# A change to a kernel

A Trainium2 kernel in raw Bass. Each change is traced through the code before it is run; then its result is given, and at the end why.

## The inputs

From the reference program:

~~~python
D_MODEL = 1024
BATCH = 1
SEQ = 256
DEPTH = 1
MEM_LEN = 256
N_BRANCH = 3
MIX_W = D_MODEL // 2
CONV_K = 3
SB_HEADS = 8
SB_HEAD_DIM = MIX_W // SB_HEADS
SB_BLOCK = 128
RET_HEADS = 4
RET_HEAD_DIM = MIX_W // RET_HEADS
RET_CHUNK = 128
XA_HEADS = 4
XA_HEAD_DIM = D_MODEL // XA_HEADS
D_FF = 4 * D_MODEL
ROPE_BASE = 10000.0
EPS = 1e-6
SPLIT_POINTS = tuple(MIX_W * i for i in range(1, 11))
IN_COLS = 10 * MIX_W + N_BRANCH * D_MODEL
DEPTH_2 = 2
N_A_LAYERS = DEPTH_2 // 2
N_B_LAYERS = DEPTH_2 - N_A_LAYERS
DN_ALPHA = (2 * DEPTH_2) ** 0.25
DN_BETA = (8 * DEPTH_2) ** -0.25
SSD_EXPAND = 2
SSD_D_INNER = SSD_EXPAND * D_MODEL
SSD_HEAD_DIM = 64
SSD_N_HEADS = SSD_D_INNER // SSD_HEAD_DIM
SSD_N_GROUPS = 8
SSD_HEADS_PER_GROUP = SSD_N_HEADS // SSD_N_GROUPS
SSD_D_STATE = 128
SSD_CONV = 4
SSD_CHUNK = 128
SSD_GN = SSD_N_GROUPS * SSD_D_STATE
SSD_CONV_DIM = SSD_D_INNER + 2 * SSD_GN
SSD_IN_DIM = 2 * SSD_D_INNER + 2 * SSD_GN + SSD_N_HEADS
SSD_DT_MIN = 0.001
def setup_inputs(seed=0):
    out = dict(first_inputs(seed))
    for name, value in second_inputs(seed + 1).items():
        if name != "x":
            out[name + "_2"] = value
    return out
def setup_inputs(seed=0):
    import zlib
    import numpy as np
    out = dict(_drawn_inputs(seed))
    spreads = {}
    factors = {'b_gate': 8.0,
     'conv_b': 5.17,
     'ret_norm_g': 8.0,
     'norm_xa_g': 8.0,
     'norm_mem_g': 8.0,
     'norm_mlp_g': 3.18,
     'ssd_conv_b_2': 5.761,
     'ssd_D_2': 3.034,
     'ssd_norm_g_2': 7.69,
     'kv_norm_g_2': 8.0,
     'q_norm_g_2': 8.0,
     'ffn_conv_b_2': 6.644}
    for name, (base, spread) in spreads.items():
        noise = np.random.default_rng([zlib.crc32(name.encode()), seed]).standard_normal(out[name].shape)
        drawn = base * np.exp(spread * noise) if base else spread * noise
        out[name] = __import__('jax').numpy.asarray(drawn.astype(out[name].dtype))
    for name, factor in factors.items():
        out[name] = (out[name] * factor).astype(out[name].dtype)
    return out
~~~

## The kernel

This version passes the check below. Parts that the changes do not touch are left out, as marked.

~~~python
import math
from contextlib import ExitStack
import concourse.bass as bass
import numpy as np
from concourse import mybir
F32 = mybir.dt.float32
F32R = mybir.dt.float32r
I32 = mybir.dt.int32
ALU = mybir.AluOpType
ACT = mybir.ActivationFunctionType
AX_X = mybir.AxisListType.X
P = 128
T = 256
NT = T // P
D = 1024
KD = D // P
MIX = D // 2
SB_HEADS, SB_DIM = 8, 64
RET_HEADS, RET_DIM = 4, 128
# ... lines 20 to 22 left out
SSD_HEADS, SSD_P, SSD_GROUPS = 32, 64, 8
# ... lines 24 to 28 left out
ALPHA = 4 ** 0.25
# ... lines 30 to 32 left out
G_MLP, G_SSD, G_MIX = 552, 560, 576
UNIT = 2048
# ... lines 35 to 40 stand in the diff
def ssd_steps():
    steps = [("none", 0)] * SSD_PER_UNIT
# ... lines 43 to 48 left out
    steps += [("tail", SSD_HEADS), ("mean", 3), ("none", 0), ("scale", 3)]
    steps += [("none", 0)] * (SSD_PER_UNIT * (SSD_UNITS - 2) - 3 - len(steps)) + [("yT", 6), ("yT", 7), ("none", 0)]
    return steps + [("none", 0)] * (SSD_PER_UNIT * 2)
SSD_STEPS = ssd_steps()
def scores_after(n):
    what, h = SSD_STEPS[n + 1] if n + 1 < len(SSD_STEPS) else ("none", 0)
# ... lines 55 to 67 left out
def constants():
# ... lines 69 to 80 left out
    for h in range(RET_HEADS):
        rel = np.arange(T)[None, :] - i[:, None]
        decay = np.where(rel >= 0, np.exp(np.maximum(rel, 0) * gamma[h]), 0.0) * RET_DIM ** -0.5
# ... lines 84 to 93 left out
class Plan:
    def __init__(self):
        self.units, self.at = [], {}
        self.drains, self.fills = [0] * 8, [0] * 8
        self.use = {}
        self.turn, self.summed = 0, 0
    def unit(self, key, w, k0, kt, c0, n):
        assert key not in self.at, key
        self.at[key] = len(self.units)
        self.units.append((w.rearrange("(k p) n -> p k n", p=P)[:, k0:k0 + kt, c0:c0 + n], kt, n))
    def gemm(self, key, unit, bank=None):
# ... lines 105 to 107 left out
        self.use[key] = (bank, self.drains[bank], ("unit", self.at[unit]))
# ... lines 109 to 111 left out
        self.use[key] = (bank, self.drains[bank], ("fill", self.fills[bank]))
# ... lines 113 to 115 left out
        bank, self.turn = self.turn, (self.turn + 1) % 4
# ... lines 117 to 119 left out
        self.use[key] = (bank, self.drains[bank], (signal, value))
# ... lines 121 to 150 left out
def plan(w):
# ... lines 152 to 155 left out
    SQ, SK, SV, RET, CB, CC, CH, GATE = (MIX * j for j in (3, 4, 5, 6, 0, 1, 2, 10))
# ... lines 157 to 215 left out
    p.turn = 0
# ... lines 217 to 237 left out
    p.turn = 0
# ... lines 239 to 249 left out
    for what, g in MLP_ORDER:
        (mlp_up if what == "up" else mlp_down)(g)
    p.sums_by_tile("mlp", [("down", MLP_GROUPS - 1)], (4, 5, 6, 7))
    p.tile_transposes("h4", (4, 5, 6, 7))
    w_ssd = w["ssd_in_proj_2"][0]
    p.turn = 2
    for i, kt in enumerate(LEAD_K):
# ... lines 257 to 276 left out
    for u in range(SSD_UNITS):
# ... lines 278 to 282 left out
        for n in range(SSD_PER_UNIT * u, SSD_PER_UNIT * (u + 1)):
            what, h = SSD_STEPS[n]
# ... lines 285 to 295 left out
    p.sums_by_tile("so", [("so", 3, c) for c in range(2)], (6, 7, 4, 5))
    def ffn(layer, name, sum_banks, first_banks):
# ... lines 298 to 319 left out
        for what, g in FFN_ORDER:
            (ffn_up if what == "up" else ffn_down)(g)
        p.sums_by_tile(("ffn", layer), [("fd", layer, FFN_GROUPS - 1)], (4, 5, 6, 7))
# ... lines 323 to 378 left out
    p.sums_by_tile("ao", [("ao", 1, c) for c in range(2)], (0, 1, 2, 3))
    ffn(1, "h7", (0, 1, 2, 3), (6, 7))
    return p
def build(nc, w, out):
    plan_ = plan(w)
    use, at, units = plan_.use, plan_.at, plan_.units
    ctx = ExitStack()
    with ctx:
        def sb(name, shape, dt=F32):
            return ctx.enter_context(nc.sbuf_tensor(name, shape, dt))
        def sem(name):
            return ctx.enter_context(nc.semaphore(name))
# ... lines 391 to 396 left out
        r_hi, r_lo = sb("r_hi", [P, KD, T], F32R), sb("r_lo", [P, KD, T], F32R)
# ... lines 398 to 402 left out
        xn = sb("xn", [P, NT, D])
# ... lines 404 to 411 left out
        dtv, dta, dtb = (sb(n, [P, NT, SSD_HEADS]) for n in ("dtv", "dta", "dtb"))
# ... lines 413 to 465 left out
        dec = [rows[:, 1, T * b:T * b + T] for b in range(4)] + [room(14336 + T * b, T) for b in range(2)]
        after = dec0[:, 0:P]
        x_end = [dec0[:, 0:T], room(14848, T)]
        cbT = [dec0[:, T:TRI], room(15104, P)]
        to_end, since = negcum[:, 0, 1, :], negcum[:, 1, 1, :]
        log_dt, to_exp = dtv, dtb
        knT, vmN, qnT = room(0, 8, T), room(2048, NT, D), room(4096, 8, T)
        cqN, ckvN = room(6144, NT, Q_RANK), room(6912, NT, KV_RANK + ROPE)
        qrN, qrot = room(7552, NT, MIX), room(8576, NT, MIX)
        qrT, krT, krN = room(9600, 4, T), room(6144, 2, T), room(10880, NT, P)
# ... lines 476 to 480 left out
        psum = ctx.enter_context(nc.psum_tensor("psum", [P, 8, 512], F32))
        bank = [psum[:, i, :] for i in range(8)]
        landed = [sem(f"landed{i}") for i in range(SLOTS)]
        hi_split, lo_split = sem("hi_split"), sem("lo_split")
        hi_begun = sem("hi_begun")
        unit_used = sem("unit_used")
        bank_summed = sem("bank_summed")
        filled = [sem(f"filled{i}") for i in range(8)]
        drained = [sem(f"drained{i}") for i in range(8)]
        x_in = [sem(f"x_in{t}") for t in range(NT)]
        ident_in = sem("ident_in")
        cst_in, cst_a_in, pv_in = sem("cst_in"), sem("cst_a_in"), sem("pv_in")
        mem_in, small_in, pos_in = sem("mem_in"), sem("small_in"), sem("pos_in")
        row_in = [sem(f"row_in{s}") for s in range(2)]
        act_step, dve_step = sem("act_step"), sem("dve_step")
        pool_step = sem("pool_step")
        x_hi = sem("x_hi")
        conv_lo, merged_lo, up_lo, f_lo, f_tap = (sem(n) for n in ("conv_lo", "merged_lo", "up_lo", "f_lo", "f_tap"))
        g_mix_in, squared = sem("g_mix_in"), sem("squared")
        x_scaled = [sem(f"x_scaled{t}") for t in range(NT)]
        first_in, first_hi, zeroed = sem("first_in"), sem("first_hi"), sem("zeroed")
        ms_ready, rstd_ready = sem("ms_ready"), sem("rstd_ready")
        normed = sem("normed")
        row_landed = [sem(f"row_landed{i}") for i in range(SSD_RING)]
        rows_stored, row_masked, s_exp = sem("rows_stored"), sem("row_masked"), sem("s_exp")
        sb_ln, sb_l_ready, sb_exp, sb_a_ready, sb_av = (sem(n) for n in ("sb_ln", "sb_l_ready", "sb_exp", "sb_a_ready", "sb_av"))
        q_rot, rg_sig, ret_out, merged_done = (sem(n) for n in ("q_rot", "rg_sig", "ret_out", "merged_done"))
# ... lines 508 to 514 stand in the diff
        s_conv, s_silu, xdt_ready, s_w, ssd_y, y_done = (sem(n) for n in ("s_conv", "s_silu", "xdt_ready", "s_w", "ssd_y", "y_done"))
        z_tanh, sk_zeroed = sem("z_tanh"), sem("sk_zeroed")
        lat_ready, q_roped, m_max, m_exp, m_p, m_o = (sem(n) for n in ("lat_ready", "q_roped", "m_max", "m_exp", "m_p", "m_o"))
        sin_arg, sin_done, stored = (sem(n) for n in ("sin_arg", "sin_done", "stored"))
# ... lines 519 to 521 left out
        def wait_bank(eng, key):
            b, _, (kind, n) = use[key]
            if kind == "unit":
                eng.wait_ge(unit_used, n + 1)
            elif kind == "fill":
                eng.wait_ge(filled[b], n + 1)
            else:
                eng.wait_ge({"sb_av": sb_av, "ssd_y": ssd_y, "m_o": m_o, "bank_summed": bank_summed}[kind], n)
            return bank[b]
# ... lines 531 to 538 left out
        def pair(b, n=2):
# ... lines 540 to 542 left out
        for u, (src, kt, n) in enumerate(units):
# ... lines 544 to 676 left out
        def _(act):
# ... lines 678 to 682 left out
            def chain(ins):
                mark(ins)
                act.wait_ge(act_step, steps[0])
# ... lines 686 to 693 left out
            def hi_half(i):
                _, kt, n = units[nxt[0]]
                s, c = nxt[0] % SLOTS, slice(kt * n // 2 * i, kt * n // 2 * (i + 1))
                act.wait_ge(landed[s], landings[nxt[0]])
                A(whi[s][:, c], raw[s][:, c], ACT.Copy).then_inc(hi_split if i else hi_begun, 1)
                nxt[0] += i
# ... lines 700 to 881 left out
                tile_part("h4", 0, c)
            hi()
            tile_part("h4", 1, 0)
            copy_bank(ftN[:, 0, 0:256], ("ft4", 0, 0), lambda b: b[:, 0:256])
            copy_bank(ftN[:, 0, 256:LEAD], ("ft4", 1, 0), lambda b: b[:, 0:LEAD - 256])
            tile_part("h4", 1, 1)
# ... lines 888 to 890 left out
            act.wait_ge(dt_sum, 1)
            chain(A(dtv[:, :, :], dtb[:, :, :], ACT.Abs))
            chain(A(dtv[:, :, :], dtv[:, :, :], ACT.Exp, scale=-1.0))
# ... lines 894 to 900 stand in the diff
            def ssd_silu(m):
# ... lines 902 to 904 left out
            def xs_copy(j):
                copy_bank(xsN[:, :, 256 * j:256 * j + 256], ("xsN", j), pair)
# ... lines 907 to 927 left out
            A(since, negcum[:, 1, 0, :], ACT.Exp, scale=-1.0).then_inc(factors_ready, 1)
            def copy_scores(g):
                b = wait_bank(act, ("CB", g))
                if g >= 2:
                    act.wait_ge(off_done, g - 1)
                A(cbT[g % 2], b[:, P:T], ACT.Copy).then_inc(cb_copied, 1)
# ... lines 934 to 939 left out
            def decay(h):
                act.wait_ge(row_masked, h + 1)
# ... lines 942 to 951 stand in the diff
            for u in range(SSD_UNITS):
                for n, (what, h) in enumerate(SSD_STEPS[SSD_PER_UNIT * u:SSD_PER_UNIT * (u + 1)]):
# ... lines 954 to 959 stand in the diff
                                key, c = ("zz", u // 2 - 1, t), MIX * (u // 2 - 1)
                                b = wait_bank(act, key)
                                A(szN[:, t, c:c + MIX], b[:, :], ACT.Tanh, scale=0.5).then_inc(z_tanh, 1)
                        if u < SSD_UNITS - 1:
                            hi_half(0)
                    if n == 3 and u < SSD_UNITS - 1:
                        hi_half(1)
# ... lines 967 to 982 stand in the diff
                            act.wait_ge(unit_used, at[("so", h // 2 - 2, 1)] + 1)
# ... lines 984 to 1013 left out
            def ffn(layer, name):
# ... lines 1015 to 1114 left out
        def _(dve):
# ... lines 1116 to 1121 left out
            def chain(ins):
                mark(ins)
                dve.wait_ge(dve_step, steps[0])
# ... lines 1125 to 1134 left out
            def lo_piece(i):
# ... lines 1136 to 1138 left out
                ins = V.tensor_tensor(wlo[s][:, c], raw[s][:, c], whi[s][:, c].bitcast(F32), ALU.subtract)
# ... lines 1140 to 1142 left out
            def lo_half(i):
                if nxt[0] < n_units:
# ... lines 1145 to 1150 left out
                    ins = V.tensor_tensor(wlo[s][:, c], raw[s][:, c], whi[s][:, c].bitcast(F32), ALU.subtract)
# ... lines 1152 to 1167 left out
            def scaled_part_bank(lo_, hi_, key, tile, col):
# ... lines 1169 to 1171 left out
                for ct in range(2):
                    ins = V.scalar_tensor_tensor(lo_[:, tile + ct, :], b[:, T * ct:T * ct + T], pv[:, col + ct:col + ct + 1],
# ... lines 1174 to 1178 left out
            def done(key):
                return drained[use[key][0]]
# ... lines 1181 to 1197 left out
            halves = (slice(0, 512), slice(512, D))
# ... lines 1199 to 1217 left out
            def residual(name, eps, rms, alpha=None, after_tile=None, scale=None):
                wide = use[name(0, 0)][2][0] == "bank_summed"
                order = [(c, t) for t in range(NT) for c in range(2)] if wide else [(c, t) for c in range(2) for t in range(NT)]
                for n, (c, t) in enumerate(order):
                    key = name(c, t)
                    b = wait_bank(dve, key)
                    x_ = xn[:, t, halves[c]]
                    if scale is not None:
                        V.scalar_tensor_tensor(x_, b[:, :], scale[:, t:t + 1], x_, ALU.mult, ALU.add).then_inc(done(key), 1)
                    elif alpha is None:
                        V.tensor_tensor(x_, x_, b[:, :], ALU.add).then_inc(done(key), 1)
                    else:
                        V.scalar_tensor_tensor(x_, x_, alpha, b[:, :], ALU.mult, ALU.add).then_inc(done(key), 1)
                    wait_drained(dve, key)
                    mark(V.bn_stats(bn[:, t, c, :], x_))
                    if c == 1:
                        dve.wait_ge(dve_step, steps[0])
                        mark(V.bn_aggr(mv[:, t, :], bn[:, t, 0:2, :]))
# ... lines 1236 to 1249 stand in the diff
                    mark(V.bn_aggr(mv[:, t, :], bn[:, t, 0:2, :]))
                    tile_inverse(t, RMS_EPS if rms else LN_EPS, rms)
                    power = powers[0]
                    def weigh(c):
                        key = name(c, t)
                        x_, b = xn[:, t, halves[c]], bank[use[key][0]][:, :]
                        if rms:
                            ins = V.tensor_tensor(x_, b, rows[:, 1, halves[c]], ALU.mult)
                        else:
                            ins = V.scalar_tensor_tensor(x_, b, mv[:, t, 0:1], rows[:, 0, halves[c]], ALU.subtract, ALU.mult)
                        ins.then_inc(done(key), 1)
                    def scale(c):
                        x_ = xn[:, t, halves[c]]
# ... lines 1263 to 1313 left out
            for i, half_rounded in enumerate((first_hi, hi_split)):
                dve.wait_ge(half_rounded, 1)
                c = slice(UNIT // 2 * i, UNIT // 2 * (i + 1))
                ins = V.tensor_tensor(wlo[0][:, c], raw[0][:, c], whi[0][:, c].bitcast(F32), ALU.subtract)
# ... lines 1318 to 1348 left out
            for k in range(14):
# ... lines 1350 to 1390 left out
                if k in (10, 11):
                    x_ = rN[k - 10]
# ... lines 1393 to 1512 left out
            def xa_sum(c, tiles):
                for t in tiles:
                    key, x_ = ("wxo", c, t), xn[:, t, halves[c]]
# ... lines 1516 to 1563 left out
            layer_norm(lambda c, t: ("mlp", c, t), 2, lo_name="h4", rms=True, piece=lo_piece)
# ... lines 1565 to 1568 left out
            dve.wait_ge(dve_step, steps[0])
            for t in range(NT):
# ... lines 1571 to 1578 stand in the diff
            lo()
            for m in range(16):
# ... lines 1581 to 1583 left out
                tile = 16 + 2 * BC_ORDER[m] if m < 8 else 2 * (m - 8)
                if m == 5:
                    b = wait_bank(dve, "cum")
                    sums = b[:, 0:2 * SSD_HEADS].rearrange("p (t h) -> p t h", t=NT)
                    dve.wait_ge(dt_log, 3)
                    V.tensor_tensor(to_end, b[:, 2 * SSD_HEADS:3 * SSD_HEADS], log_dt[:, 0, :], ALU.add)
                    V.tensor_tensor(to_exp[:, :, :], log_dt[:, :, :], sums, ALU.subtract)
                    V.tensor_scalar(negcum[:, :, 0, :], sums, -1.0, None, ALU.mult).then_inc(done("cum"), 1)
                if m == 7:
                    b = wait_bank(dve, "cumT")
                    V.tensor_scalar(crow[:, :], b[0:SSD_HEADS, 0:T], -1.0, None, ALU.mult).then_inc(done("cumT"), 1)
                wait_drained(dve, key)
                for tap in (2, 1, 0):
                    for ct in range(2):
                        y = scv[m % 2][:, ct, :]
                        ins = V.scalar_tensor_tensor(y, spad[m % 2][:, ct, tap:tap + T], pv[:, 32 * tap + tile + ct:32 * tap + tile + ct + 1],
# ... lines 1600 to 1626 left out
            def scale_off(g):
                dve.wait_ge(off_done, g + 1)
                y = bank[use[("y", g)][0]][:, T:2 * T].rearrange("p (h d) -> p h d", d=SSD_P)
                V.tensor_tensor(y, y, since[:, 4 * g:4 * g + 4].unsqueeze(2).to_broadcast([P, 4, SSD_P]), ALU.mult).then_inc(off_scaled, 1)
# ... lines 1631 to 1635 left out
            def gate(q):
                for g in range(2):
                    wait_drained(dve, ("y", 2 * q + g))
                for t in range(NT):
                    y = yN[q % 2][:, t, :]
                    wait_drained(dve, ("zz", q, t))
                    V.tensor_tensor(y, y, szN[:, t, MIX * q:MIX * q + MIX], ALU.mult).then_inc(y_gated, 1)
            def gate_half(q, g):
# ... lines 1644 to 1647 left out
                V.tensor_tensor(y, y, szN[:, :, MIX * q + 256 * g:MIX * q + 256 * g + 256], ALU.mult).then_inc(y_gated, 1)
            def group_means(q):
                dve.wait_ge(y_squared, 4 * q + 4)
# ... lines 1651 to 1656 stand in the diff
            last_norm = [what for what, _ in SSD_STEPS].index("tail") // SSD_PER_UNIT
            for u in range(SSD_UNITS):
# ... lines 1659 to 1664 stand in the diff
                        lo_half(1)
                    if n == 2 and u in (2, 4, 6, 8):
                        for t in range(NT):
# ... lines 1668 to 1670 left out
                            V.scalar_tensor_tensor(s, s, 1.0, bank[use[key][0]][:, :], ALU.add, ALU.mult).then_inc(done(key), 1)
                    q = h // 8
                    if what == "head":
# ... lines 1674 to 1688 stand in the diff
                            scale_to_end(1)
                        if h % 8 == 5 and q < 3:
# ... lines 1691 to 1698 left out
                    if what == "tail":
                        add_sums(7)
                        gate_half(3, 1)
                    if what == "mean":
                        power = group_means(h)
                        if h == 3:
                            wait_inverse(power)
                            for i in range(4):
# ... lines 1707 to 1712 stand in the diff
                if g in (0, FFN_GROUPS - 1):
                    wait_drained(dve, ("fu", layer, g, x))
# ... lines 1715 to 1717 left out
                for tap in (1, 0):
                    for ct in range(2):
# ... lines 1720 to 1722 left out
                        ins = V.scalar_tensor_tensor(y, fpad[g % 2][x][:, ct, tap:tap + T], pv[:, wcol:wcol + 1], y, ALU.mult, ALU.add)
# ... lines 1724 to 1731 left out
            def ffn_part(layer, g, base):
                s = slice(2 * (g % 4), 2 * (g % 4) + 2)
                dve.wait_ge(x_hi, base + g + 1)
                V.tensor_tensor(r_lo[:, s, :], fcv[g % 2][0], r_hi[:, s, :].bitcast(F32), ALU.subtract).then_inc(f_lo, 1)
            def ffn(layer):
                base = parts[0]
# ... lines 1738 to 1743 stand in the diff
                        ffn_taps(layer, g, x)
                    ffn_prod(layer, g)
# ... lines 1746 to 1749 left out
            def ffn_pads():
# ... lines 1751 to 1753 left out
                        steps[0] += 1
# ... lines 1755 to 1761 stand in the diff
            lo()
# ... lines 1763 to 1772 left out
            part(r_lo[:, 2, :], bank[use[("latq", 1)][0]][:, 0:T], r_hi[:, 2, :]).then_inc(done(("latq", 1)), 1)
# ... lines 1774 to 1840 left out
            lo()
# ... lines 1842 to 1858 stand in the diff
                    pe.wait_ge(drained[b], n)
# ... lines 1860 to 1869 stand in the diff
                return view(whi[u % SLOTS], kt, n), view(wlo[u % SLOTS], kt, n), kt, n
            def b_unit(u, x_hi_, x_lo_, outs, tile0=0, ready=None, between=None, filled_by=None):
                w_hi, w_lo, kt, n = weights(u)
                for c in range(n // P):
                    if c % 2 == 0:
                        b = outs(c // 2)
                    if between is not None:
                        between(c)
# ... lines 1878 to 1885 left out
                last.then_inc(unit_used, 1)
            def both(b, w_hi_k, w_lo_k, k, kt):
# ... lines 1888 to 1890 left out
                M(b[:, 0:T], w_lo_k, h_hi[:, k, :], start=False, stop=False)
                return M(b[:, :], w_hi_k, h_both[:, :, k, :], start=False, stop=k == kt - 1)
            def both_unit(u, keys, between=None):
                w_hi, w_lo, kt, _ = weights(u)
                for c in range(2):
                    b = claim(keys[c])
                    if between is not None:
                        between(c)
                    for k in range(kt):
# ... lines 1900 to 1906 stand in the diff
                        if ready is not None and t == 0:
                            ready(tile0 + k)
                        if between is not None and k % 2 == 0:
# ... lines 1910 to 1927 stand in the diff
            def last_two(us, x_hi_, x_lo_, tile0, banks, before):
                for t in range(NT):
                    for c in range(2):
                        w_hi, w_lo, kt, n = weights(us[c])
                        for k in range(kt):
# ... lines 1933 to 1941 stand in the diff
                            if (t, c) == (0, 0):
                                ready(i)
                            w_hi, w_lo, kt, _ = weights(us[i])
                            for k in range(kt):
# ... lines 1946 to 1952 stand in the diff
            def tile_transpose(name, t, c):
                halves_normed[0] += 1
                pe.wait_ge(normed, halves_normed[0])
                b = claim((name, t, c))
                for k in range(4):
                    last = nc.tensor.transpose(b[:, P * k:P * k + P], xn[:, t, P * (4 * c + k):P * (4 * c + k) + P], ident)
                last.then_inc(fill((name, t, c)), 1)
            def first_tile(name):
# ... lines 1961 to 1966 stand in the diff
                    for j in range(4):
                        if j % 2 == 0:
                            halves_normed[0] += 1
                            pe.wait_ge(normed, halves_normed[0])
                        b = claim((name, j)) if t == 0 else bank[use[(name, j)][0]]
# ... lines 1972 to 1979 left out
            def xT_ready(name):
                def ready(tile):
# ... lines 1982 to 2047 left out
            banks = [claim(("sv", t)) for t in range(NT)]
# ... lines 2049 to 2051 left out
            for k in range(14):
# ... lines 2053 to 2078 left out
                if k < 8:
                    if k % 2 == 0:
                        banks = [claim(("r", k // 2, t)) for t in range(NT)]
# ... lines 2082 to 2144 left out
            def quad(name, kchunks, x_hi_, x_lo_, tile_of, ready):
                banks = []
# ... lines 2147 to 2156 left out
            for c in range(2):
                if c == 1:
                    transpose_x("h2", hN)
                banks = [claim(("xv", c, t)) for t in range(NT)]
# ... lines 2161 to 2220 left out
            for c in range(2):
                a_unit(at[("wxo", 1, c)], h_hi, h_lo, 4, wxo[c], False, True, c == 1, ready=None if c else xo_ready,
                       between=first_half_raw if c else None)
# ... lines 2224 to 2245 left out
            def mlp_down(g):
                pe.wait_ge(up_lo, g + 1)
                wide_unit(at[("down", g)], r_hi, r_lo, 2 * (g % 3), mlp_banks, g == 0, False)
            mlp_up(0)
            mlp_up(1)
            mlp_banks = [[claim(("mlp", c, t)) for t in range(NT)] for c in range(2)]
            mlp_down(0)
            for what, g in MLP_ORDER[2:-2]:
# ... lines 2254 to 2260 stand in the diff
                        first.append(claim(first_key(t)))
                    wait_drained(pe, (name, t, c))
                    w_hi, w_lo, kt, n = weights(us[c])
                    ts = slice(P * t, P * t + P)
                    for k in range(kt):
                        if inside is not None and k == 3:
                            inside()
                        last = three(first[t][:, 0:n], h_hi[:, 4 * c + k, ts], h_lo[:, 4 * c + k, ts], w_hi[:, k, :], w_lo[:, k, :],
                                     (c, k) == (0, 0), (c, k) == (1, kt - 1))
                    if t == 1:
                        last.then_inc(unit_used, 1)
# ... lines 2272 to 2286 left out
                first, backs = [], []
# ... lines 2288 to 2295 left out
            def ssd_lead():
# ... lines 2297 to 2326 left out
                first, backs = [], []
                tile_transpose("h4", 0, 1)
# ... lines 2329 to 2331 left out
                half(0, 1, 1, lambda: tile_transpose("h4", 1, 0))
                tile_transpose("h4", 1, 1)
# ... lines 2334 to 2364 left out
            for j in range(8):
                b_unit(at[("xc", j)], h_hi, h_lo, one(("xc", j)),
                       between=(lambda c: xs_transpose(j - 2) if c == 1 else None) if j >= 2 else None)
            xs_transpose(6)
            y_bank, y_next, so_banks = [], [], []
# ... lines 2370 to 2391 left out
            def ssd_step(n):
                what, h = SSD_STEPS[n]
                if what == "head":
                    if h >= 2:
                        ssd_y_of(h - 2)
                    if h == 1 or h and h % 4 == 0:
                        ssd_off(h // 4)
                if what == "tail":
                    ssd_y_of(SSD_HEADS - 2)
                    ssd_y_of(SSD_HEADS - 1)
                if what == "yT":
                    q, j = h // 2, h % 2
                    pe.wait_ge(y_done, 4 * q + 4)
                    b = claim(("yT", h))
                    for ct in range(2):
                        for t in range(NT):
                            c = P * (2 * j + ct)
                            last = nc.tensor.transpose(b[:, T * ct + P * t:T * ct + P * t + P], yN[q % 2][:, t, c:c + P], ident)
                    last.then_inc(fill(("yT", h)), 1)
                if scores_after(n) is not None:
                    ssd_scores(scores_after(n))
            for u in range(SSD_UNITS):
                c, k = u // 2, u % 2
                if c < 4:
                    if k == 0:
                        banks = [claim(("zz", c, t)) for t in range(NT)]
# ... lines 2418 to 2420 left out
                else:
                    q = c - 4
                    if q == 0:
                        so_banks.append([claim(("so", k, t)) for t in range(NT)])
                    for j in range(2):
                        wait_drained(pe, ("yT", 2 * q + j))
                    if q == 3:
# ... lines 2428 to 2435 stand in the diff
                second_block = lead(name, [at[key] for key in keys], lambda t: ("ft", layer, t), keys)
                for what, g in FFN_ORDER:
                    if what == "up":
                        for x in range(2):
                            if g == FFN_GROUPS - 1:
                                b_unit(at[("fu", layer, g, x)], h_hi, h_lo, one(("fu", layer, g, x)))
                            else:
                                both_unit(at[("fu", layer, g, x)], [("fu", layer, g, x, c) for c in range(2)],
                                          between=second_block if (g, x) == (1, 0) else None)
                    elif g < FFN_GROUPS - 2:
# ... lines 2446 to 2455 stand in the diff
                    b = claim((name, j))
                    for ct, (src, tile) in enumerate(sources[2 * j:2 * j + 2]):
# ... lines 2458 to 2581 left out
            def mo_ready(tile):
                if tile % 2 == 0:
                    wait_drained(pe, ("mo", tile // 2 - 2))
            def attend_at(first):
                def between(n):
# ... lines 2587 to 2600 stand in the diff
         "ssd_conv_b_2", "ssd_dt_bias_2", "ssd_A_log_2", "ssd_D_2", "ssd_norm_g_2", "ssd_out_proj_2", "kv_down_proj_2", "kv_norm_g_2",
# ... lines 2602 to 2616 left out
~~~

## The check

Each version is built for the chip and then run in the instruction-level simulator with its race detector on. The run must end, and the outputs must be finite and agree with the reference within bounds. A version can fail by a data race, a semaphore race, a deadlock, NaN or inf, wrong values, a read of memory that it has not written, or a refusal by the build. The simulator fills memory that was never written with NaN and refuses most reads of bytes that still belong to an earlier tile.

## Change 1, to the kernel above

~~~diff
--- before.py
+++ after.py
@@ -35,6 +35,7 @@
 MLP_GROUPS = D_FF // 256
 FFN_GROUPS = FFN // 256
 SSD_UNITS, SSD_PER_UNIT = 16, 4
+RESIDUAL_FROM = 2
 SSD_RING = 6
 LEAD, LEAD_K = 2 * 256 + SSD_HEADS, (3, 3, 2)
 BC_ORDER = (6, 7, 0, 1, 2, 3, 4, 5)
@@ -508,7 +509,8 @@
         xa_max, xa_p, up_sq = sem("xa_max"), sem("xa_p"), sem("up_sq")
         f_conv, f_silu, f_prod, f_last = (sem(n) for n in ("f_conv", "f_silu", "f_prod", "f_last"))
         low_out = sem("low_out")
-        dt_sum, dt_log, dta_ready = sem("dt_sum"), sem("dt_log"), sem("dta_ready")
+        residual_in = sem("residual_in")
+        dt_sum, dt_log, dt_ready, dta_ready = sem("dt_sum"), sem("dt_log"), sem("dt_ready"), sem("dta_ready")
         y_gated, y_squared = sem("y_gated"), sem("y_squared")
         factors_ready, cb_copied, x_end_ready, off_done, off_scaled = (
             sem(n) for n in ("factors_ready", "cb_copied", "x_end_ready", "off_done", "off_scaled"))
@@ -894,7 +896,7 @@
             A(dtv[:, :, :], dtv[:, :, :], ACT.Ln, bias=1.0).then_inc(dt_log, 1)
             act.wait_ge(small_in, 96)
             A(expa[:, :], row_alog[:, :], ACT.Exp).then_inc(dt_log, 1)
-            act.wait_ge(dta_ready, 2)
+            act.wait_ge(dt_ready, 1)
             A(log_dt[:, :, :], dtv[:, :, :], ACT.Ln).then_inc(dt_log, 1)
             nc.scalar.preload_act_table_set("silu_and_others")
             hi()
@@ -942,10 +944,10 @@
                 d = dec[h % SSD_RING]
                 A(d[:, 0:P], d[:, 0:P], ACT.Exp, bias=to_exp[:, 0, h:h + 1])
                 A(d[:, P:T], d[:, P:T], ACT.Exp, bias=to_exp[:, 1, h:h + 1]).then_inc(s_exp, 1)
-            def sum_squares(q):
-                act.wait_ge(y_gated, 2 * q + 2)
+            def sum_squares(q, groups=(0, 1)):
+                act.wait_ge(y_gated, 2 * q + 1 if groups == (0,) else 2 * q + 2)
                 for t in range(NT):
-                    for g in range(2):
+                    for g in groups:
                         i, c = 2 * t + g, MIX * q + 256 * g
                         A(szN[:, t, c:c + 256], yN[q % 2][:, t, 256 * g:256 * g + 256], ACT.Square,
                           accum_out=msq[:, i:i + 1]).then_inc(y_squared, 1)
@@ -954,6 +956,7 @@
                     if (u, n) == (0, 0):
                         copy_scores(0)
                         decay(0)
+                        decay(1)
                     if n == 1:
                         if u in (2, 4, 6, 8):
                             for t in range(NT):
@@ -967,16 +970,18 @@
                     if what == "head":
                         if h and h % 4 == 0:
                             copy_scores(h // 4)
-                        if h > 0:
+                        if h > 1:
                             decay(h)
                         if h > 8 and h % 8 == 4:
                             group_norm(h // 8 - 1)
+                    if what == "tail":
+                        sum_squares(3, (0,))
                     if what == "mean":
-                        sum_squares(h)
+                        sum_squares(h, (1,) if h == 3 else (0, 1))
                     if what == "scale":
-                        for i in range(2):
-                            hi_half(i)
+                        hi_half(0)
                         group_norm(h)
+                        hi_half(1)
                     if what == "yT":
                         tile = 2 * (h % 4)
                         if h >= 4:
@@ -1236,14 +1241,17 @@
                         tile_inverse(t, eps, rms)
                         if after_tile is not None and t == 0:
                             after_tile()
-            def layer_norm(name, uses, alpha=ALPHA, lo_name=None, rms=False, piece=None):
+            def add_residual(name, unit, places):
+                dve.wait_ge(unit_used, at[unit] + 1)
+                for c, t in places:
+                    b = bank[use[name(c, t)][0]][:, :]
+                    V.scalar_tensor_tensor(b, xn[:, t, halves[c]], ALPHA, b, ALU.mult, ALU.add).then_inc(residual_in, 1)
+            def layer_norm(name, uses, lo_name=None, rms=False, piece=None):
                 def add(c, t):
                     x_ = xn[:, t, halves[c]]
                     b = wait_bank(dve, name(c, t))[:, :]
                     if rms:
                         chain(V.scalar_tensor_tensor(b, b, inv_ms[:, t:t + 1], x_, ALU.mult, ALU.add))
-                    else:
-                        chain(V.scalar_tensor_tensor(b, x_, alpha, b, ALU.mult, ALU.add))
                     mark(V.bn_stats(bn[:, t, c, :], b))
                 def finish(t, after=None):
                     dve.wait_ge(dve_step, steps[0])
@@ -1571,8 +1579,10 @@
                 wait_drained(dve, ("ft4", 1, t))
             V.tensor_tensor(dtb[:, :, :], ftN[:, :, 512:LEAD], row_dt[:, :].unsqueeze(1).to_broadcast([P, NT, SSD_HEADS]), ALU.add)\
                 .then_inc(dt_sum, 1)
+            dve.wait_ge(dt_log, 1)
+            V.scalar_tensor_tensor(dtv[:, :, :], dtb[:, :, :], 1e-30, dtv[:, :, :], ALU.max, ALU.add).then_inc(dt_ready, 1)
+            dve.wait_ge(dt_ready, 1)
             dve.wait_ge(dt_log, 2)
-            chain(V.scalar_tensor_tensor(dtv[:, :, :], dtb[:, :, :], 0.0, dtv[:, :, :], ALU.max, ALU.add))
             for t in range(NT):
                 V.scalar_tensor_tensor(dta[:, t, :], dtv[:, t, :], -1.0, expa[:, :], ALU.mult, ALU.mult).then_inc(dta_ready, 1)
             V.tensor_scalar(after, tri, -1.0, 1.0, ALU.mult, ALU.add).then_inc(dta_ready, 1)
@@ -1651,6 +1661,15 @@
                 V.tensor_scalar(ms[:, 0:4], msq[:, 0:4], 1.0 / 256, 4 * LN_EPS, ALU.mult, ALU.add).then_inc(ms_ready, 1)
                 powers[0] += 1
                 return powers[0]
+            so_sum = lambda c, t: ("so", c, t)
+            def weigh_decay(h):
+                dve.wait_ge(s_exp, h + 1)
+                b = wait_bank(dve, ("CB", h // 4))
+                if h % 4 == 0:
+                    dve.wait_ge(cb_copied, h // 4 + 1)
+                d = dec[h % SSD_RING].rearrange("p (a t) -> p a t", a=2)
+                V.tensor_tensor(d, d, b[:, 0:2 * T].rearrange("p (a t) -> p a t", a=2)[:, :, 0:P], ALU.mult)\
+                    .then_inc(done(("CB", h // 4)) if h % 4 == 3 else s_w, 1)
             dve.wait_ge(s_conv, 16)
             prepare(0)
             scale_to_end(0)
@@ -1659,6 +1678,10 @@
                 for n, (what, h) in enumerate(SSD_STEPS[SSD_PER_UNIT * u:SSD_PER_UNIT * (u + 1)]):
                     if what == "tail":
                         lo_half(1)
+                    if (u, n) == (0, 3):
+                        weigh_decay(0)
+                        scale_off(0)
+                        weigh_decay(1)
                     if n == 3 and u < last_norm:
                         lo_half(0)
                     if n == 1 and 0 < u < last_norm:
@@ -1674,15 +1697,8 @@
                         if h > 8 and h % 8 == 2:
                             add_sums(2 * q - 1)
                             gate(q - 1)
-                        dve.wait_ge(s_exp, h + 1)
-                        b = wait_bank(dve, ("CB", h // 4))
-                        if h % 4 == 0:
-                            dve.wait_ge(cb_copied, h // 4 + 1)
-                        if h == 2:
-                            scale_off(0)
-                        d = dec[h % SSD_RING].rearrange("p (a t) -> p a t", a=2)
-                        V.tensor_tensor(d, d, b[:, 0:2 * T].rearrange("p (a t) -> p a t", a=2)[:, :, 0:P], ALU.mult)\
-                            .then_inc(done(("CB", h // 4)) if h % 4 == 3 else s_w, 1)
+                        if h > 1:
+                            weigh_decay(h)
                         if h % 4 == 1 and h > 1:
                             scale_off(h // 4)
                         if h == 1:
@@ -1707,6 +1723,10 @@
                                 lo_half(i % 2)
                     if what == "yT":
                         scaled_part_bank(r_lo, r_hi, ("yT", h), 2 * (h % 4), G_SSD + 2 * h)
+                    if (u, n) == (10, 1):
+                        add_residual(so_sum, ("so", 0, 1), [(1, 0), (1, 1)])
+                    if (u, n) == (11, 3):
+                        add_residual(so_sum, ("so", 1, 0), [(0, 0), (0, 1)])
             for i in range(2):
                 lo_half(i)
             def ffn_taps(layer, g, x):
@@ -1738,6 +1758,9 @@
                 for _ in range(3):
                     lo()
                 for g in range(FFN_GROUPS):
+                    if RESIDUAL_FROM + 2 <= g < RESIDUAL_FROM + 6:
+                        i = g - RESIDUAL_FROM - 2
+                        add_residual(lambda c, t: ("ffn", layer, c, t), ("fd", layer, g - 2), [(i % 2, i // 2)])
                     for x in range(2):
                         if g:
                             lo()
@@ -1755,7 +1778,7 @@
                 dve.wait_ge(dve_step, steps[0])
             ffn_pads()
             lo()
-            layer_norm(lambda c, t: ("so", c, t), 3, lo_name="h5")
+            layer_norm(so_sum, 3, lo_name="h5")
             ffn(0)
             lo()
             layer_norm(lambda c, t: ("ffn", 0, c, t), 4, lo_name="h6")
@@ -1842,17 +1865,22 @@
             attend(8)
             attend(9)
             lo()
+            ao_sum = lambda c, t: ("ao", c, t)
+            add_residual(ao_sum, ("ao", 0, 0), [(0, 0), (0, 1)])
             attend(10)
+            add_residual(ao_sum, ("ao", 0, 1), [(1, 0), (1, 1)])
             lo()
             lo()
             ffn_pads()
-            layer_norm(lambda c, t: ("ao", c, t), 5, lo_name="h7")
+            layer_norm(ao_sum, 5, lo_name="h7")
             ffn(1)
             layer_norm(lambda c, t: ("ffn", 1, c, t), 6)
         @block.tensor
         def _(pe):
             M = nc.tensor.matmul
-            halves_normed = [0]
+            halves_normed, residuals = [0], [0]
+            def residual_after(n):
+                pe.wait_ge(residual_in, residuals[0] + n)
             def claim(key):
                 b, n, _ = use[key]
                 if n:
@@ -1860,10 +1888,10 @@
                 return bank[b]
             def fill(key):
                 return filled[use[key][0]]
-            def three(o, a_hi, a_lo, b_hi, b_lo, start, stop_):
-                M(o, a_hi, b_hi, start=start, stop=False)
-                M(o, a_hi, b_lo, start=False, stop=False)
-                return M(o, a_lo, b_hi, start=False, stop=stop_)
+            def three(o, a_hi, a_lo, b_hi, b_lo, start, stop_, resumed=False):
+                M(o, a_hi, b_hi, start=start, stop=False, skip_group_check=resumed)
+                M(o, a_hi, b_lo, start=False, stop=False, skip_group_check=resumed)
+                return M(o, a_lo, b_hi, start=False, stop=stop_, skip_group_check=resumed)
             def weights(u):
                 _, kt, n = units[u]
                 pe.wait_ge(lo_split, u + 1)
@@ -1900,7 +1928,7 @@
                         cs = slice(P * c, P * c + P)
                         last = both(b, w_hi[:, k, cs], w_lo[:, k, cs], k, kt)
                 last.then_inc(unit_used, 1)
-            def a_unit(u, x_hi_, x_lo_, tile0, banks, first, final, summed=False, ready=None, between=None):
+            def a_unit(u, x_hi_, x_lo_, tile0, banks, first, final, summed=False, ready=None, between=None, resumed=False):
                 w_hi, w_lo, kt, n = weights(u)
                 for t in range(NT):
                     for k in range(kt):
@@ -1910,18 +1938,21 @@
                             between((kt * t + k) // 2)
                         ts = slice(P * t, P * t + P)
                         last = three(banks[t][:, 0:n], x_hi_[:, tile0 + k, ts], x_lo_[:, tile0 + k, ts], w_hi[:, k, :], w_lo[:, k, :],
-                                     first and k == 0, final and k == kt - 1)
+                                     first and k == 0, final and k == kt - 1, resumed)
                     if summed and t == 0:
                         last.then_inc(bank_summed, 1)
                 last.then_inc(unit_used, 1)
-            def wide_unit(u, x_hi_, x_lo_, tile0, banks, first, final, summed=False):
+            def wide_unit(u, x_hi_, x_lo_, tile0, banks, first, final, summed=False, since=None):
                 w_hi, w_lo, kt, _ = weights(u)
                 for t in range(NT):
                     for c in range(2):
+                        turn = None if since is None else since - 2 * t - c
+                        if turn == 1:
+                            residual_after(2 * t + c + 1)
                         for k in range(kt):
                             ts, cs = slice(P * t, P * t + P), slice(512 * c, 512 * c + 512)
                             last = three(banks[c][t][:, :], x_hi_[:, tile0 + k, ts], x_lo_[:, tile0 + k, ts], w_hi[:, k, cs], w_lo[:, k, cs],
-                                         first and k == 0, final and k == kt - 1)
+                                         first and k == 0, (final or turn == 0) and k == kt - 1, turn is not None and turn > 0)
                         if summed and (t, c) != (NT - 1, 1):
                             last.then_inc(bank_summed, 1)
                 last.then_inc(unit_used, 1)
@@ -1933,9 +1964,9 @@
                             before(t, c, k)
                             ts = slice(P * t, P * t + P)
                             last = three(banks[c][t][:, :], x_hi_[:, tile0 + k, ts], x_lo_[:, tile0 + k, ts], w_hi[:, k, :], w_lo[:, k, :],
-                                         False, k == kt - 1)
+                                         False, k == kt - 1, True)
                         last.then_inc(bank_summed if t == 0 else unit_used, 1)
-            def last_two_wide(us, ready, x_hi_, x_lo_, tiles, banks, before):
+            def last_two_wide(us, ready, x_hi_, x_lo_, tiles, banks, before, resumed):
                 for t in range(NT):
                     for c in range(2):
                         for i in range(2):
@@ -1946,7 +1977,7 @@
                                 before(t, c, kt * i + k)
                                 ts, cs = slice(P * t, P * t + P), slice(512 * c, 512 * c + 512)
                                 last = three(banks[c][t][:, :], x_hi_[:, tiles[i] + k, ts], x_lo_[:, tiles[i] + k, ts], w_hi[:, k, cs], w_lo[:, k, cs],
-                                             False, (i, k) == (1, kt - 1))
+                                             False, (i, k) == (1, kt - 1), resumed)
                             if (t, c, i) == (1, 1, 0):
                                 last.then_inc(unit_used, 1)
                         last.then_inc(unit_used if (t, c) == (1, 1) else bank_summed, 1)
@@ -1961,6 +1992,12 @@
                 def before(t, c, k):
                     if (t, c, k) == (1, 1, 2):
                         tile_transpose(name, 0, 0)
+                return before
+            def residual_first(inner):
+                def before(t, c, k):
+                    if k == 0:
+                        residual_after(2 * c + t + 1)
+                    inner(t, c, k)
                 return before
             def transpose_x(name, src):
                 for t in range(NT):
@@ -2254,7 +2291,7 @@
                 (mlp_up if what == "up" else mlp_down)(g)
             pair = (MLP_GROUPS - 2, MLP_GROUPS - 1)
             last_two_wide([at[("down", g)] for g in pair], lambda i: pe.wait_ge(up_lo, pair[i] + 1), r_hi, r_lo,
-                          [2 * (g % 3) for g in pair], mlp_banks, first_tile("h4"))
+                          [2 * (g % 3) for g in pair], mlp_banks, first_tile("h4"), False)
             def lead(name, us, first_key, back_keys):
                 def half(t, c, inside=None):
                     if c == 0:
@@ -2428,8 +2465,10 @@
                         if k == 0:
                             last_two([at[("so", q, c)] for c in range(2)], r_hi, r_lo, 4, so_banks, first_tile("h5"))
                         continue
-                    a_unit(at[("so", q, k)], r_hi, r_lo, 4 * (q % 2), so_banks[k], q == 0, False,
-                           between=lambda n: ssd_step(SSD_PER_UNIT * u + n))
+                    if (q, k) in ((1, 1), (2, 0)):
+                        residual_after(2 * q)
+                    a_unit(at[("so", q, k)], r_hi, r_lo, 4 * (q % 2), so_banks[k], q == 0, q == 1 - k,
+                           between=lambda n: ssd_step(SSD_PER_UNIT * u + n), resumed=q > 1 - k)
             def ffn(layer, name, before_last):
                 banks = []
                 keys = [("fu", layer, 0, x) for x in range(2)]
@@ -2446,10 +2485,12 @@
                         if g == 0:
                             banks += [[claim(("ffn", layer, c, t)) for t in range(NT)] for c in range(2)]
                         pe.wait_ge(f_lo, 11 * layer + g + 1)
-                        wide_unit(at[("fd", layer, g)], r_hi, r_lo, 2 * (g % 4), banks, g == 0, False)
+                        wide_unit(at[("fd", layer, g)], r_hi, r_lo, 2 * (g % 4), banks, g == 0, False, since=g - RESIDUAL_FROM)
+                residuals[0] += 4
                 pair = (FFN_GROUPS - 2, FFN_GROUPS - 1)
                 last_two_wide([at[("fd", layer, g)] for g in pair], lambda i: pe.wait_ge(f_lo, 11 * layer + pair[i] + 1), r_hi, r_lo,
-                              [2 * (g % 4) for g in pair], banks, before_last)
+                              [2 * (g % 4) for g in pair], banks, before_last, True)
+            residuals[0] += 4
             ffn(0, "h5", first_tile("h6"))
             def latents(name, sources):
                 for j in range(2):
@@ -2587,14 +2628,16 @@
                     if n % 2:
                         attend(first + n // 2)
                 return between
+            ao_before = residual_first(first_tile("h7"))
             def before_second(t, c, k):
                 if (t, c) == (0, 0) and k % 2 == 0:
                     wait_drained(pe, ("mo", 2 + k // 2))
-                first_tile("h7")(t, c, k)
+                ao_before(t, c, k)
             ao = [[claim(("ao", c, t)) for t in range(NT)] for c in range(2)]
-            a_unit(at[("ao", 0, 0)], r_hi, r_lo, 4, ao[0], True, False, ready=mo_ready, between=attend_at(7))
-            a_unit(at[("ao", 0, 1)], r_hi, r_lo, 4, ao[1], True, False, between=attend_at(9))
+            a_unit(at[("ao", 0, 0)], r_hi, r_lo, 4, ao[0], True, True, ready=mo_ready, between=attend_at(7))
+            a_unit(at[("ao", 0, 1)], r_hi, r_lo, 4, ao[1], True, True, between=attend_at(9))
             last_two([at[("ao", 1, c)] for c in range(2)], r_hi, r_lo, 0, ao, before_second)
+            residuals[0] += 4
             ffn(1, "h7", lambda t, c, k: None)
 NAMES = ["x", "mem", "norm_mix_g", "w_in", "b_gate", "conv_w", "conv_b", "ret_norm_g", "w_branch", "w_o", "norm_xa_g", "norm_mem_g",
          "w_xq", "w_xkv", "w_xo", "norm_mlp_g", "w_up", "w_down", "final_g", "positions_2", "ssd_in_proj_2", "ssd_conv_w_2",
~~~

### Trace

1. Hunks in order.
- `RESIDUAL_FROM = 2`; new semaphores `residual_in`, `dt_ready`.
- ACT: the `Ln` into `log_dt` waits `dt_ready` 1 instead of `dta_ready` 2.
- ACT: `sum_squares` takes groups; `decay(1)` moves to (u, n) = (0, 0); the last norm is split over "tail" and "mean"; in "scale" a `hi_half` moves behind `group_norm`.
- DVE: `add_residual` writes the sum banks in PSUM; `layer_norm` loses its own alpha add.
- DVE: the `dtv` update moves before `dt_log` 2 and floors at 1e-30.
- DVE: `weigh_decay`; heads 0 and 1 and `scale_off(0)` move to (0, 3).
- DVE: residual adds at (10, 1), (11, 3), in `ffn` at g = 4..7, and around `attend(10)`.
- PE: `residual_after`, groups closed early, and `resumed` passed as `skip_group_check`.

2. The dt hunk: which bytes are involved? The build says `log_dt, to_exp = dtv, dtb`, so `log_dt` is `dtv`. ACT's `A(log_dt[:, :, :], dtv[:, :, :], ACT.Ln)` therefore overwrites `dtv` in place, [128, 2, 32] fp32.

3. Run of the ACT side. `Abs`, `Exp`, `Ln` on `dtv`, the last raising `dt_log` to 1. `Exp` into `expa` raises it to 2. Then `act.wait_ge(dt_ready, 1)` and the in-place `Ln`, raising `dt_log` to 3.

4. Run of the DVE side. `dt_sum` is raised after `dtb`. It waits `dt_log` 1, writes `dtv` = max(dtb, 1e-30) + dtv, raising `dt_ready` to 1. It waits `dt_ready` 1 and `dt_log` 2. Then for t = 0 and 1 it issues `V.scalar_tensor_tensor(dta[:, t, :], dtv[:, t, :], -1.0, expa[:, :], ...)`, each a read of `dtv`, raising `dta_ready`.

5. Does anything hold ACT's write of `dtv` until both reads have finished? The old wait was `dta_ready` 2, which two reads and the `after` op could reach; on DVE's in-order queue its second increment came from the t = 1 read. That wait is removed. The new one, `dt_ready` 1, is met by the op before the reads. DVE's waits on `dt_log` before the reads are 1 and 2, both raised before ACT's in-place `Ln`, and `dt_ready` 1 comes from DVE's own update; none orders the reads ahead of it. The Trainium skill's architecture page says engines run in parallel and synchronise only through semaphores. ACT's write and DVE's reads of the same bytes are unordered on every schedule. No printed wait stands between ACT's `dt_ready` wait and the `Ln`. If `Ln` wins, `dta` becomes -ln(dt)·expa, which is wrong as well.

6. The rest of that hunk. The read of `dtb` by DVE after its own write is covered, since `dt_log` 1 follows ACT's `dt_sum` wait. The write of `dtv` follows ACT's first `Ln`. The floor 1e-30 prevents ln(0). The fault is in the one lost edge only.

7. `so` sums on PE. `final` is `q == 1 - k`: k = 1 closes at q = 0, k = 0 at q = 1. `resumed` is `q > 1 - k`: from q = 1 and q = 2. DVE adds c = 1 at (10, 1) after unit ("so", 0, 1), giving `residual_in` 2; PE at (1, 1) waits 2·1 = 2. DVE adds c = 0 at (11, 3), giving 4; PE at (2, 0) waits 4. Counts agree and the writes lie between `unit_used` and `residual_in`.

8. Accumulating onto DVE-written PSUM: do the bits survive? DVE writes leave `has_written` alone, and the bits were set by the earlier matmuls of each bank; resumed matmuls use `start=False`, so they add. The operands are fp32, with one PSUM tensor input and one SBUF input, so the op is legal.

9. `ffn` counts. Turn = g - 2 - 2t - c. Bank (c, t) = (0, 0) closes at g = 2 and resumes at 3 waiting 1; (1, 1) closes at g = 5 and resumes at 6 waiting 4. DVE at g = 4..7 has i = 0..3, places (0,0), (1,0), (0,1), (1,1), waiting units fd 2..5. These match. `residuals[0]` is 4 for layer 0, 8 for `ao`, 12 for layer 1, by the three later `+= 4` lines and the one before `ffn(0)`. Whether DVE has split fd g-2 before trip g rests on left-out lines, such as `FFN_ORDER`.

10. `ao`: `residual_first` waits 2c + t + 1, so (t, c) order (0,0), (0,1), (1,0), (1,1) waits 1, 3, 2, 4. DVE adds (0,0), (0,1), then (1,0), (1,1). Each wait covers its bank.

11. `scale_off(0)` at (0, 3) waits `off_done` 1, which PE raises in `ssd_off(0)` at the step of head 1, a step of index 4 or more, so in unit 1 or later. DVE's `lo_half(0)` of trip 0 stands after this wait. Could PE need that split to reach head 1? The number of units split before the loop and the bodies of `ssd_off` and `prepare` are left out, so this remains open. It lies later than step 5 in any run.

12. `sum_squares(3, (0,))` waits `y_gated` 7 and the mean part waits 8; the counts of `y_squared` stay 2 + 2 = 4, as `group_means` needs. `hi_half(1)` after `group_norm(3)` keeps the same halves in order; `group_norm` is left out.

13. Weighing: the unordered `dtv` overwrite is certain from printed lines and comes before the SSD loop. A hang at step 11 is only possible and later. No build refusal shows in the printed lines. The forecast is that the race detector reports ACT's in-place `Ln` on `dtv` against DVE's `dta` reads.

Verdict before the run: it fails with a data race (chance of passing: 4 in 100).

### Result

The version failed with a data race.

~~~text
RaceCondition: Single-core race (core 0)
READ(dtv) without proper synchronization with prior op WRITE(dtv) which is Activation instruction #294, but this READ is only synchronized with Activation instructions through #293.
Prior Instruction I-1294 : ACT Activation wait:S[dt_ready]>=1 out=[dt.float32@dtv_set:[[64, 128], [1, 64]]] in=[dt.float32@dtv_set:[[64, 128], [1, 64]], 0, 1, 0] func=ActivationFunctionType.Ln  update:S[dt_log]++1
Current Instruction I-3404 : DVE TensorScalarPtr wait:S[dt_log]>=2 out=[dt.float32@dta_set:[[64, 128], [1, 32]]] in=[dt.float32@dtv_set:[[64, 128], [1, 32]], -1, dt.float32@expa_set:[[32, 128], [1, 32]]] op0=AluOpType.mult reverse0=False op1=AluOpType.mult reverse1=False apply_transpose=False is_tensor_scalar_addr=False is_scalar_tensor_tensor=True is_tensor_tensor_scan=False negate_second_output=False  update:S[dta_ready]++1
~~~

## Trying a fix

Step 5 found this fault. The message's WRITE is ACT's in-place `Ln` (I-1294), which waits only on `dt_ready` 1. Its READ is DVE's `dta` op (I-3404). This repair holds `Ln` until both reads finish, which `dta_ready` 2 counts.

~~~diff
--- before.py
+++ after.py
@@ -897,5 +897,5 @@
             act.wait_ge(small_in, 96)
             A(expa[:, :], row_alog[:, :], ACT.Exp).then_inc(dt_log, 1)
-            act.wait_ge(dt_ready, 1)
+            act.wait_ge(dta_ready, 2)
             A(log_dt[:, :, :], dtv[:, :, :], ACT.Ln).then_inc(dt_log, 1)
             nc.scalar.preload_act_table_set("silu_and_others")
~~~

Both `dta` reads precede the second increment of `dta_ready`, and they need only `dt_log` 1 and 2 from ACT, so the edge closes the race without a cycle. `dt_ready` still orders DVE's own update before its reads, and the early floor at 1e-30 stays. The remaining risk is step 11: `scale_off(0)` at (0, 3) stands before a weight split that PE may need. Left-out lines decide that, so passing is somewhat more likely than not. Chance of passing: 66 in 100.

The patched version passed the check.

The run confirms that `dta_ready` 2 removes the race and that no second fault stops the simulator; the patched version was not run on a chip. It cures the fault. It gives up the overlap of the `Ln` with the `dta` reads, while the early update of `dtv` stays. A separate buffer for `log_dt` would be another place to mend. The forecast's doubt over `scale_off(0)` was a guess at left-out lines.

## Why change 1 failed

The deciding rule comes from the Trainium skill's architecture page: engines run in parallel, so accesses by two engines to the same bytes, at least one of them a write, need a semaphore between them. Before the change, `act.wait_ge(dta_ready, 2)` supplied it.

A chip would be exposed too: reads after the `Ln` would give a `dta` built from ln(dt). That is not run.

The trace in hindsight. Step 5 decided it.

Step 9 is false in "by the three later `+= 4` lines and the one before `ffn(0)`": the code prints three such lines in all, executed four times, the last after its value is needed; the values 4, 8 and 12 are right.

Step 11 rested on left-out lines. The patched version keeps `scale_off(0)` at (0, 3) and runs to the end, so no deadlock showed in the simulator. Step 9's doubt about the split before trip g rested on left-out lines as well, and the pass settles it for the simulator.

To carry over. When a change makes a wait on another engine earlier, list every earlier access by another engine to the buffer that the waiting instruction overwrites, following aliases such as `log_dt`, and check that the new wait, or another that still stands, holds the write until each of them has finished.
